# A change to a kernel

A Trainium2 kernel in raw Bass. Each change is traced through the code before it is run; then its result is given, and at the end why.

## The inputs

From the reference program:

~~~python
D_MODEL = 1024
BATCH = 1
SEQ = 512
DEPTH = 1
N_META = 16
BLOCK = 128
WINDOW = 128
PAD_FRONT = BLOCK - N_META
ATTN_HEADS = 8
ATTN_KV_HEADS = 2
HEAD_DIM = 64
ROPE_THETA = 10000.0
ATTN_Q_W = ATTN_HEADS * HEAD_DIM
ATTN_KV_W = ATTN_KV_HEADS * HEAD_DIM
GLA_HEADS = 4
GLA_KEY_DIM = 64
GLA_VAL_DIM = 128
GLA_K_W = GLA_HEADS * GLA_KEY_DIM
GLA_V_W = GLA_HEADS * GLA_VAL_DIM
GLA_GATE_RANK = 16
GLA_GATE_NORM = 16.0
GLA_CHUNK = 64
N_GROUPS = 4
EXPERTS_PER_GROUP = 8
EXPERT_TOP_K = 2
EXPERT_FF = 256
NORM_EPS = 1e-6
MASK_VALUE = -1e30
IN_WIDTHS = (ATTN_Q_W, ATTN_KV_W, ATTN_KV_W,
             GLA_K_W, GLA_K_W, GLA_V_W, GLA_V_W,
             GLA_GATE_RANK,
             D_MODEL, D_MODEL)
IN_TOTAL = sum(IN_WIDTHS)
kernel_name = "hybrid_swa_sink_gla_hmoe_meta"
_drawn_inputs = setup_inputs
def setup_inputs(seed: int = 0) -> dict:
    key = jax.random.key(seed)
    ks = jax.random.split(key, 20)
    f32 = jnp.float32
    def nrm(k, shape, scale):
        return jax.random.normal(k, shape, f32) * scale
    L = DEPTH
    E = EXPERTS_PER_GROUP
    return {
        "x": nrm(ks[0], (BATCH, SEQ, D_MODEL), 1.0),
        "meta_tokens": nrm(ks[1], (N_META, D_MODEL), 1.0),
        "norm1_w": 1.0 + nrm(ks[2], (L, D_MODEL), 0.02),
        "w_in": nrm(ks[3], (L, D_MODEL, IN_TOTAL), D_MODEL ** -0.5),
        "q_norm_w": 1.0 + nrm(ks[4], (L, HEAD_DIM), 0.02),
        "k_norm_w": 1.0 + nrm(ks[5], (L, HEAD_DIM), 0.02),
        "attn_sinks": nrm(ks[6], (L, ATTN_HEADS), 0.5),
        "gla_gate_up": nrm(ks[7], (L, GLA_GATE_RANK, GLA_K_W), GLA_GATE_RANK ** -0.5),
        "gla_gate_bias": nrm(ks[8], (L, GLA_K_W), 0.02),
        "gla_norm_w": 1.0 + nrm(ks[9], (L, GLA_VAL_DIM), 0.02),
        "w_attn_branch": nrm(ks[10], (L, ATTN_Q_W, D_MODEL), ATTN_Q_W ** -0.5),
        "w_gla_branch": nrm(ks[11], (L, GLA_V_W, D_MODEL), GLA_V_W ** -0.5),
        "w_out": nrm(ks[12], (L, D_MODEL, D_MODEL), D_MODEL ** -0.5),
        "norm2_w": 1.0 + nrm(ks[13], (L, D_MODEL), 0.02),
        "router_group": nrm(ks[14], (L, D_MODEL, N_GROUPS), D_MODEL ** -0.5),
        "router_expert": nrm(ks[15], (L, N_GROUPS, D_MODEL, E), D_MODEL ** -0.5),
        "expert_w_gate": nrm(ks[16], (L, N_GROUPS, E, D_MODEL, EXPERT_FF), D_MODEL ** -0.5),
        "expert_w_up": nrm(ks[17], (L, N_GROUPS, E, D_MODEL, EXPERT_FF), D_MODEL ** -0.5),
        "expert_w_down": nrm(ks[18], (L, N_GROUPS, E, EXPERT_FF, D_MODEL), EXPERT_FF ** -0.5),
    }
def setup_inputs(seed=0):
    import zlib
    import numpy as np
    out = dict(_drawn_inputs(seed))
    spreads = {}
    factors = {'q_norm_w': 8.0,
     'k_norm_w': 7.59,
     'attn_sinks': 8.0,
     'gla_gate_bias': 7.129,
     'gla_norm_w': 3.216,
     'norm2_w': 2.89}
    for name, (base, spread) in spreads.items():
        noise = np.random.default_rng([zlib.crc32(name.encode()), seed]).standard_normal(out[name].shape)
        drawn = base * np.exp(spread * noise) if base else spread * noise
        out[name] = __import__('jax').numpy.asarray(drawn.astype(out[name].dtype))
    for name, factor in factors.items():
        out[name] = (out[name] * factor).astype(out[name].dtype)
    return out
~~~

## The kernel

This version passes the check below. Parts that the changes do not touch are left out, as marked.

~~~python
from contextlib import ExitStack
import numpy as np
import concourse.bass as bass
from concourse import mybir
F32 = mybir.dt.float32
F32R = mybir.dt.float32r
BF16 = mybir.dt.bfloat16
U32 = mybir.dt.uint32
I32 = mybir.dt.int32
ALU = mybir.AluOpType
ACT = mybir.ActivationFunctionType
AX = mybir.AxisListType
D = 1024
T = 512
P = 128
NB = T // P
KT = D // P
# ... lines 18 to 21 left out
GC = 64
NCH = T // GC
RANK = 16
NG, EPG, FF = 4, 8, 256
NE = NG * EPG
# ... lines 27 to 30 left out
SLOT = 64
PAIRS = NE // 2
BODIES = PAIRS // 2
# ... lines 34 to 38 left out
DOWN_BANKS = ((4, 5), (6, 7))
ROWS_BANKS = (0, 1, 2, 3)
W_BANKS = (4, 7)
# ... lines 42 to 47 stand in the diff
KW = P + NM
CST = {}
_o = 0
for _n, _w in (("ident", 128), ("mask", 288), ("cc", NB * DH), ("ss", NB * DH), ("ccm", DH), ("ssm", DH),
               ("slots", SLOT), ("pad", LOGITS), ("att_mask", 128), ("tok", NB + 1)):
# ... lines 53 to 76 left out
    put("slots", np.tile(np.arange(1, SLOT + 1, dtype=np.float32), (P, 1)))
# ... lines 78 to 83 left out
class Banks:
    def __init__(self, tiles, full, free, families):
        self.tiles, self.full, self.free, self.families = tiles, full, free, families
        self.uses = [0] * len(tiles)
# ... lines 88 to 103 left out
    def get(self, name):
        return self.tiles[self.where[name][0]]
    def read(self, name):
        return self.free[self.where[name][0]]
    def emptied(self, name):
        b, n = self.where[name]
        return self.free[b], n
# ... lines 111 to 119 left out
CHUNKS = weight_chunks()
NCHUNK = len(CHUNKS)
# ... lines 122 to 126 left out
    kind = CHUNKS[c][0]
    if kind in ("gd", "kg", "vg", "kva"):
        return ("unit", c, "m")
    return ("unit", c, 1 if kind in ("qg", "ga", "gg") else 3)
def schedule():
# ... lines 132 to 151 left out
    pairs = [(b, i) for b in range(NB) for i in range(4)]
# ... lines 153 to 170 left out
    for n in range(4 * NB):
        s += [("unit", WO + n % 4, n // 4)] + ([("lo", 25)] if n == 0 else [])
        s += [("hT", n - 1)] if n >= 1 else []
# ... lines 174 to 182 stand in the diff
def layer_kernel(nc, x, meta_tokens, norm1_w, w_in, q_norm_w, k_norm_w, attn_sinks, gla_gate_up, gla_gate_bias,
                 gla_norm_w, w_attn_branch, w_gla_branch, w_out, norm2_w, router_rows, norm2_rows,
                 expert_w_gate, expert_w_up, expert_w_down, table, triangle, rows_hbm, out):
    with ExitStack() as ctx:
        def sb(name, shape, dt=F32):
            return ctx.enter_context(nc.sbuf_tensor(name, shape, dt))
        def sem(name):
            return ctx.enter_context(nc.semaphore(name))
# ... lines 191 to 193 left out
        norm2 = sb("norm2", [P, KT])
# ... lines 195 to 201 left out
        tri_r = sb("tri_r", [P, P], F32R)
        minus_half = sb("minus_half", [P, 16])
        ones = sb("ones", [P, P], F32R)
        stat = sb("stat", [P, 16])
        rstd = sb("rstd", [P, 16])
        def C(name, rows=P):
            a, b = CST[name]
            return cst[0:rows, a:b]
# ... lines 210 to 212 left out
        def at(name, offset, shape, dt=F32):
            size = int(np.prod(shape[1:])) * 4
            assert offset + size <= arena_size, (name, offset, size, arena_size)
            return nc.alloc_sbuf_tensor_at(name, shape, dt, offset=arena_start + offset)
        K1 = 1024
# ... lines 218 to 222 left out
        G = 82 * K1
# ... lines 224 to 226 left out
        mhi = at("mhi", 48 * K1, [P, KT, T], F32R)
        mlo = at("mlo", 64 * K1, [P, KT, T], F32R)
# ... lines 229 to 263 left out
        def more(name, shape, dt=F32):
            t = at(name, place[0], shape, dt)
            place[0] += (int(np.prod(shape[1:])) * (2 if dt == BF16 else 4) + 31) // 32 * 32
            return t
# ... lines 268 to 293 left out
        xs = [at(f"xs{i}", (8 + 4 * i) * K1, [P, D]) for i in range(2)]
        WE = arena_size - 96 * K1
# ... lines 296 to 303 left out
        b1 = more("b1", [P, NB, 12])
        chosen = more("chosen", [P, NB, NE], F32R)
        rank = more("rank", [P, NB, NE])
        n_round = more("n_round", [P, 12])
        rounds_i = more("rounds_i", [P, 1], I32)
        info = more("info", [P, NB, PAIRS, 8], BF16)
        row_no = more("row_no", [P, PAIRS], U32)
        row_block = more("row_block", [P, 2])
        pause = more("pause", [P, 9])
        pair_w = more("pair_w", [P, PAIRS])
        assert place[0] <= WE, (place[0] / K1, WE / K1)
# ... lines 315 to 333 stand in the diff
        banks = Banks(tiles, [sem(f"bank{i}_full") for i in range(8)], [sem(f"bank{i}_free") for i in range(8)],
                      {"unit": [0, 1, 2], "S": [3, 4], "T": [5, 6], "O": [7]})
# ... lines 336 to 384 left out
        s_ranked = sem("ranks_multiplied")
        s_router = sem("router_weighted")
        s_xs_loc = [sem(f"rows{b}_scaled") for b in range(NB)]
        s_sq2 = sem("residual_squares")
        s_m2 = sem("residual_means")
        s_r2 = sem("residual_rstd")
        s_xsd = [sem(f"rows{b}_stored") for b in range(NB)]
        s_rows0 = sem("gathered_rows_cleared")
        s_info = sem("token_values_ready")
        s_rexp = sem("router_exps")
        s_rdiff = sem("router_differences")
        s_choice = sem("experts_chosen")
# ... lines 397 to 402 stand in the diff
        s_tkm = sem2("row_numbers_multiplied")
        s_idx = sem2("row_numbers_ready")
        s_block = sem2("row_blocks_known")
        s_pw = sem("slot_weights_ready")
        s_seen = sem2("row_numbers_seen")
        s_xg = sem2("rows_gathered")
        s_xt = [sem(f"rows{g}_transposed") for g in range(4)]
        s_xgT = [sem(f"rows{g}_weighted") for g in range(4)]
        s_pwm = sem("slot_weights_multiplied")
# ... lines 412 to 416 left out
        s_ohTm = sem2("onehot_transposed")
# ... lines 418 to 424 left out
        s_add = [sem(f"scatter_bank{i}_added") for i in range(4)]
# ... lines 426 to 434 left out
        def w_view(t, c):
            kind, c0, n, kt = CHUNKS[c]
# ... lines 437 to 442 stand in the diff
            return (max(b - 1, 0) * KW, KW + P if b else KW)
        def head_before(n, k):
# ... lines 445 to 448 left out
            def link(ins):
                count[0] += 1
                ins.then_inc(s, 1)
                eng.wait_ge(s, count[0])
# ... lines 453 to 457 left out
        consts = [(cst[:, 0:P], table[:, 0:P]), (norm1_1[:, :], norm1_w), (cst[:, P:], table[:, P:]),
# ... lines 459 to 467 left out
                  (sinks[:, :], attn_sinks[0, :].partition_broadcast(P)),
                  (gate_up[0:RANK, :], gla_gate_up[0]), (gate_up[RANK:RANK + 1, :], gla_gate_bias),
# ... lines 470 to 475 stand in the diff
        def _(pe):
            def mm3(ps, lhi, llo, rhi, rlo, kt):
# ... lines 478 to 490 left out
            def first_outputs():
# ... lines 492 to 496 left out
                for ks in (range(KT - 1), (KT - 1,)):
# ... lines 498 to 502 left out
                    for i, (ps, wh, wl) in enumerate(pair):
# ... lines 504 to 506 left out
                        if ks[-1] == KT - 1:
                            last.then_inc(banks.done(("unit", WO + i, 0)), 1)
            pe.wait_ge(s_early, EARLY_DMAS * 16)
            pe.wait_ge(s_ones, 3)
            for step in SCHEDULE:
# ... lines 512 to 736 left out
                elif kind == "logit":
# ... lines 738 to 741 left out
                    pe.wait_ge(*banks.emptied(("hT", n)))
# ... lines 743 to 746 left out
                                                start=(k == 0), stop=(k == KT - 1))
                    if q == 3:
# ... lines 749 to 764 stand in the diff
                for b in range(NB):
# ... lines 766 to 781 stand in the diff
                def slot_values(j):
# ... lines 783 to 793 stand in the diff
                            last.then_inc(s_xt[g], 1)
                def expert_gate_up(i, s, f):
                    for k in range(KT):
                        for j in range(2):
                            last = nc.tensor.matmul(tiles[GU_BANK[s]][j * SLOT:(j + 1) * SLOT, f * FF:(f + 1) * FF],
                                                    xgT[:, k, s * P + j * SLOT:s * P + (j + 1) * SLOT], we[s][j][f][:, k, :],
# ... lines 800 to 813 left out
                def last_scatter(i, n):
# ... lines 815 to 825 left out
                    pe.wait_ge(s_ylo[1], n + 1)
                    for u in range(6):
                        add_rows(u, 1)
# ... lines 829 to 851 stand in the diff
                            pe.wait_ge(s_ohT[s], n + 1)
                        onehot_transposes()
                    pe.wait_ge(s_xgT[2], n + 1)
                    pe.wait_ge(s_xgT[3], n + 1)
                    pe.wait_ge(s_wgu[1], 64 * n + 64)
                    expert_gate_up(i, 1, 0)
                    for k in range(4):
                        pe.wait_ge(s_add[k], 2 * n + 1)
# ... lines 860 to 863 left out
                    elif i + 1 == BODIES:
                        for s in range(2):
                            pe.wait_ge(s_oh[s], n + 2)
                            slot_matmul(s, 0, 0, 2).then_inc(s_tkm[s], 1)
# ... lines 868 to 879 left out
                    elif i + 1 == BODIES:
                        for s in range(2):
                            pe.wait_ge(s_idx[s], n + 2)
# ... lines 883 to 890 left out
                    pe.wait_ge(s_wd[1], 32 * n + 32)
                    expert_down(1, 0)
# ... lines 893 to 898 stand in the diff
                        pe.wait_ge(s_ylo[s], n + 1)
                    for u in range(8):
                        b, half = u // 2, u % 2
                        if u >= 4:
                            pe.wait_ge(s_add[u % 4], 2 * n + 2)
                        cols_ = slice(half * 512, (half + 1) * 512)
                        for s in range(2):
                            for part in (y_hi, y_lo):
                                last = nc.tensor.matmul(tiles[SCATTER_BANKS[u % 4]][:, :], onehotT[i % 3][s][:, b, :],
                                                        part[s][:, cols_], start=(s == 0 and part is y_hi),
                                                        stop=(s == 1 and part is y_lo))
                        last.then_inc(s_sc[u % 4], 1)
        @block.sync
        def _(sp):
            def load_w(c):
# ... lines 914 to 920 stand in the diff
            for c in range(2):
                load_w(c)
            sp.dma_start(xm[:, :], meta_tokens).then_inc(s_meta, 16)
            for dst, src in consts[EARLY_DMAS:]:
                sp.dma_start(dst, src).then_inc(s_const, 16)
            for c in range(2, NCHUNK):
                load_w(c)
            def load(pair, s, gate_up, slots=(0, 1)):
                for j in slots:
                    e = pair * 2 + j
                    for i, w in ((0, expert_w_gate), (1, expert_w_up)) if gate_up else ((2, expert_w_down),):
                        src = w[0].rearrange("g e a n -> (g e) a n")[bass.ds(e, 1), :, :]
                        src = src.rearrange("o (p k) n -> p (o k) n", p=P) if gate_up else \
                            src.rearrange("o (k p) n -> p (o k) n", p=P)
                        sp.dma_start(we[s][j][i][:, :, :], src).then_inc((s_wgu if gate_up else s_wd)[s], 16)
            def reload(i, n):
                for s in range(2):
                    sp.wait_ge(s_gu[s], n)
                    load(2 * i + s, s, True)
                for s in range(2):
                    sp.wait_ge(s_down[s], n)
                    load(2 * i + s, s, False)
# ... lines 943 to 956 stand in the diff
                reload(i, i)
            sp.wait_ge(s_rounds, 1)
            rounds = sp.value_load(rounds_i[0:1, 0:1], min_val=1, max_val=T // SLOT)
            with sp.If(rounds > 1):
                with sp.Fori(1, rounds) as r:
                    with sp.Fori(0, BODIES) as i:
                        reload(i, r * BODIES + i)
            for u in range(2 * NB):
                b, cols_ = u // 2, slice(u % 2 * 512, (u % 2 + 1) * 512)
                sp.wait_ge(s_add[u % 4], rounds * (2 * BODIES) + u // 4)
                sp.dma_start(out[0, b * P:(b + 1) * P, cols_], h[:, b, cols_]).then_inc(s_out, 16)
            sp.wait_ge(s_out, 16 * 2 * NB)
        @block.scalar
        def _(act):
# ... lines 971 to 974 left out
            def squares(src, rows, width):
                if norms[0]:
# ... lines 977 to 982 stand in the diff
                                     accum_out=b1[:, b, 8:9]).then_inc(s_rexp, 1)
                nc.scalar.activation(b1[:, b, 9:10], b1[:, b, 7:8], ACT.Exp, scale=b1[:, b, 5:6]).then_inc(s_rexp, 1)
            for step in SCHEDULE:
                kind = step[0]
                if kind in ("prep", "hi"):
# ... lines 988 to 994 left out
                    if c == 1:
                        nc.scalar.activation(wh[:, :, 0:P], raw[:, :, 0:P], ACT.Copy).then_inc(s_half_hi, 1)
                        wh, raw = wh[:, :, P:CW], raw[:, :, P:CW]
                    nc.scalar.activation(wh, raw, ACT.Copy).then_inc(s_hi, 1)
# ... lines 999 to 1012 left out
                elif kind == "xT":
                    act.wait_ge(s_set, 1)
                    nc.scalar.activation(rstd[:, 15:16], stat[:, 15:16], ACT.Square)
                    for half in range(2):
                        act.wait_ge(*banks.filled(("norm1", half)))
                        nc.scalar.activation(norm1_b[:, half * 512:(half + 1) * 512], banks.get(("norm1", half))[:, :],
                                             ACT.Copy).then_inc(banks.read(("norm1", half)), 1)
# ... lines 1020 to 1131 left out
                elif kind == "PT":
# ... lines 1133 to 1142 left out
                    nc.scalar.activation(ptm[0][0:NM, :], ps[0:NM, 256:384], ACT.Copy).then_inc(banks.read(name), 1)
                elif kind in ("oT", "ogT"):
# ... lines 1145 to 1148 left out
                    nc.scalar.activation(dst[:, :, b * P:(b + 1) * P], ps, ACT.Copy).then_inc(s, 1)
                elif kind == "hT":
                    n = step[1]
                    q, b = n % 4, n // 4
                    if n in (0, 3):
                        act.wait_ge(s_lo, WO + (3 if n == 0 else 4))
# ... lines 1155 to 1157 left out
                    nc.scalar.activation(xnT[b % 2][:, 2 * q:2 * q + 2, :], banks.get(step)[:, 0:CW].rearrange("p (k t) -> p k t", k=2),
                                         ACT.Copy).then_inc(banks.read(step), 1)
                    if n >= 2:
                        act.wait_ge(s_sq2, n - 1)
                    nc.scalar.activation(square[n % 2][:, :], h[:, b, q * CW:(q + 1) * CW], ACT.Square,
                                         accum_out=b1[:, b, q:q + 1]).then_inc(s_sq2, 1)
# ... lines 1164 to 1187 stand in the diff
                def hidden_out(s, n):
                    act.wait_ge(s_hTm[s], n + 1)
                    nc.scalar.activation(hT[s][:, :, :].rearrange("p f t -> p (f t)"),
                                         tiles[H_BANK[s]][:, 0:2 * P], ACT.Copy).then_inc(s_hT[s], 1)
                for i in range(BODIES):
                    n = r * BODIES + i
                    for s in range(2):
                        act.wait_ge(s_gu[s], n + 1)
                        nc.scalar.activation(hs[s][:, :], tiles[GU_BANK[s]][:, 0:FF], ACT.Silu).then_inc(s_silu[s], 1)
                        if s == 0:
# ... lines 1198 to 1200 left out
                            if i + 2 < BODIES:
                                onehot_out(i + 2, r * BODIES + i + 2)
                            elif i + 1 == BODIES:
                                onehot_out(0, n + 1)
                    hidden_out(1, n)
                    for s in range(2):
                        act.wait_ge(s_down[s], n + 1)
# ... lines 1208 to 1213 stand in the diff
            norms = [0]
            def norm_mean(src, rows, groups, width):
                norms[0] += 1
# ... lines 1217 to 1222 left out
                nc.vector.tensor_scalar(mean, mean, 1.0 / width, EPS,
                                        ALU.mult, ALU.add).then_inc(s_mean2, 1)
            nc.vector.memset(stat[:, :], 1.0).then_inc(s_set, 1)
            nc.vector.memset(ones[:, :].bitcast(F32), 1.0).then_inc(s_ones, 1)
# ... lines 1227 to 1231 left out
            def bc(t, shape, axis=2):
                return t.unsqueeze(axis).to_broadcast(shape)
# ... lines 1234 to 1236 left out
            def weigh(b):
# ... lines 1238 to 1245 left out
                parts = info[:, b, :, 2:8].rearrange("p r (j t) -> p r j t", t=3)
# ... lines 1247 to 1250 left out
                nc.vector.tensor_tensor(parts[:, :, :, 2], rest, parts[:, :, :, 1], ALU.subtract).then_inc(s_info, 1)
            def row_number(j, m, s):
                dve.wait_ge(s_seen[s], m + 1)
                dve.wait_ge(s_tkm[s], m + 1)
                slots = tiles[W_BANKS[s]]
                nc.vector.tensor_scalar(row_block[:, s:s + 1], slots[:, 0:1], 2.0 * T, None, ALU.add).then_inc(s_block[s], 1)
                dve.wait_ge(s_block[s], m + 1)
                nc.vector.tensor_tensor(row_no[:, 2 * j + s:2 * j + s + 1], slots[:, 1:2], row_block[:, s:s + 1],
                                        ALU.add).then_inc(s_idx[s], 1)
            for step in SCHEDULE:
# ... lines 1261 to 1346 left out
                elif kind == "z":
# ... lines 1348 to 1372 left out
                    full = [P, 2 * NCH, GC]
# ... lines 1374 to 1475 left out
                elif kind in ("oT", "ogT"):
# ... lines 1477 to 1481 left out
                    cb = slice(b * P, (b + 1) * P)
                    nc.vector.tensor_tensor(dst[:, :, cb], banks.get(step)[:, :].rearrange("p (j t) -> p j t", j=4),
                                            hi[:, :, cb].bitcast(F32), ALU.subtract).then_inc(banks.read(step), 1)
                elif kind == "rstd":
# ... lines 1486 to 1488 left out
                    nc.vector.tensor_scalar(b1[:, b, 4:5], b1[:, b, 4:5], 1.0 / D, EPS, ALU.mult, ALU.add).then_inc(s_m2, 1)
                elif kind == "route":
                    b = step[1]
                    if b == 0:
                        tok = C("tok")
                        nc.vector.tensor_copy(info[:, :, :, 0], tok[:, 0:NB].unsqueeze(2).to_broadcast([P, NB, PAIRS]))
                        nc.vector.tensor_copy(info[:, :, :, 1], tok[:, NB:NB + 1].unsqueeze(2).to_broadcast([P, NB, PAIRS]))\
                            .then_inc(s_info, 1)
                    dve.wait_ge(*banks.filled(("logits", b)))
                    nc.vector.tensor_tensor(logits[:, b, :], banks.get(("logits", b))[:, 0:LOGITS], C("pad"),
                                            ALU.add).then_inc(banks.read(("logits", b)), 1)
# ... lines 1500 to 1508 left out
                    link(nc.vector.tensor_scalar(b1[:, b, 6:7], best[:, b, 0:1], best[:, b, 1:2], 1.0, ALU.is_equal, ALU.add))
                    first_of(NE, b1[:, b, 6:7], e_tmp[:, b, :], rank[:, b, :], second[:, b, :])
                    nc.vector.scalar_tensor_tensor(chosen[:, b, :], in_group[:, b, :], best[:, b, 1:2], second[:, b, :],
                                                   ALU.is_gt, ALU.add).then_inc(s_choice, 1)
                    dve.wait_ge(s_r2, b + 1)
                    link(nc.vector.tensor_scalar(b1[:, b, 6:7], group_max[:, b, 0:1], b1[:, b, 5:6], -1.0, ALU.mult, ALU.mult))
# ... lines 1515 to 1540 stand in the diff
            with dve.Fori(0, rounds) as r:
                def slot_weights(j):
                    if j == 0:
                        dve.wait_ge(s_pwm, r + 1)
                    for s in range(2):
                        if j:
                            row_number(j, r * BODIES + j, s)
                        dve.wait_ge(s_idx[s], r * BODIES + j + 1)
                        for half in range(2):
                            rows = slice(half * SLOT, (half + 1) * SLOT)
# ... lines 1551 to 1558 stand in the diff
                                                tiles[ROWS_BANKS[g]][:, :].rearrange("p (k t) -> p k t", k=4),
                                                bc(norm2[:, 4 * half:4 * half + 4], [P, 4, P]), ALU.mult).then_inc(s_xgT[g], 1)
                def next_onehots(j):
                    for s in range(2):
                        dve.wait_ge(s_ohTm[s], r * BODIES + j)
                    for s in range(2):
# ... lines 1565 to 1571 stand in the diff
                    for s in range(2):
                        dve.wait_ge(s_silu[s], n + 1)
                        nc.vector.scalar_tensor_tensor(hg[s][:, :], tiles[GU_BANK[s]][:, FF:2 * FF], pair_w[:, 2 * i + s:2 * i + s + 1],
                                                       hs[s][:, :], ALU.mult, ALU.mult).then_inc(s_hg[s], 1)
# ... lines 1576 to 1585 left out
                    elif i + 3 == BODIES:
                        for s in range(2):
                            dve.wait_ge(s_ohTm[s], r * BODIES + BODIES)
                        nc.vector.tensor_scalar(rank[:, :, :], rank[:, :, :], -float(SLOT), None, ALU.add).then_inc(s_rank, 1)
                        dve.wait_ge(s_rank, r + 3)
# ... lines 1591 to 1601 left out
                    for u in range(8):
                        b, half = u // 2, u % 2
                        cols_ = slice(half * 512, (half + 1) * 512)
                        dve.wait_ge(s_sc[u % 4], 2 * n + u // 4 + 1)
                        if u == 0:
                            for k in range(4):
                                dve.wait_ge(s_add[k], 2 * n + 1)
# ... lines 1609 to 1614 stand in the diff
            norms = [0]
            def tt(o, a, b, op=ALU.mult):
                return nc.gpsimd.tensor_tensor(o, a, b, op)
# ... lines 1618 to 1624 left out
            def rope(x_, cosw, sinw, xn, t, dst, rows, groups, done, count):
# ... lines 1626 to 1631 left out
                tt(dst, xn, t, ALU.add).then_inc(done, 1)
# ... lines 1633 to 1638 left out
            for step in SCHEDULE:
                kind = step[0]
                if kind == "xT":
                    pool.wait_ge(s_set, 2)
                    for b in range(NB):
                        pool.wait_ge(s_mean, b + 1)
                        tt(rstd[:, b:b + 1], stat[:, b:b + 1], minus_half[:, b:b + 1], ALU.pow).then_inc(s_rstd, 1)
                elif kind == "xm" and step[1] == 0:
                    pool.wait_ge(s_mean, NB + 1)
                    tt(rstd[0:NM, NB:NB + 1], stat[0:NM, NB:NB + 1], minus_half[0:NM, 0:1], ALU.pow).then_inc(s_rstd, 1)
# ... lines 1649 to 1655 left out
                    tt(tri_r[:, :], k_tok[:, 0, :], k_tok[:, 0, :]).then_inc(s_tri, 1)
# ... lines 1657 to 1700 left out
                elif kind == "rstd":
                    b = step[1]
                    if b == NB - 1:
                        pool.wait_ge(*banks.emptied(("unit", NCHUNK - 2, b)))
# ... lines 1705 to 1707 left out
                    tt(b1[:, b, 5:6], b1[:, b, 4:5], minus_half[:, 0:1], ALU.pow).then_inc(s_r2, 1)
            def gather(j, s, m):
                pool.wait_ge(s_idx[s], m + 1)
                tt(pause[:, 1 + s:2 + s], pause[:, 0:1], pause[:, 0:1], ALU.add).then_inc(s_seen[s], 1)
                nc.gpsimd.indirect_dma_start(out=xg[:, s, :], out_offset=None, in_=rows_hbm,
                                             in_offset=bass.IndirectOffsetOnAxis(ap=row_no[:, 2 * j + s:2 * j + s + 1], axis=0),
                                             bounds_check=T - 1, oob_is_err=False).then_inc(s_xg[s], 16)
# ... lines 1715 to 1722 stand in the diff
                for j in range(1, BODIES + 1):
                    m = r * BODIES + j
                    for s in range(2):
                        pool.wait_ge(s_xt[2 * s + 1], m)
                        c = (3 if j < BODIES else 5) + s
# ... lines 1728 to 1734 stand in the diff
        "expert_w_gate", "expert_w_up", "expert_w_down"]
def lay_out(inputs):
    inputs = {k: np.asarray(v) for k, v in inputs.items()}
    rows = np.zeros((P, KT, LOGITS), np.float32)
    rows[:, :, 0:NG] = inputs["router_group"][0].reshape(KT, P, NG).transpose(1, 0, 2)
    rows[:, :, 2 * NG:] = inputs["router_expert"][0].reshape(NG, KT, P, EPG).transpose(2, 1, 0, 3).reshape(P, KT, NE)
# ... lines 1741 to 1763 left out
~~~

## The check

Each version is built for the chip and then run in the instruction-level simulator with its race detector on. The run must end, and the outputs must be finite and agree with the reference within bounds. A version can fail by a data race, a semaphore race, a deadlock, NaN or inf, wrong values, a read of memory that it has not written, or a refusal by the build. The simulator fills memory that was never written with NaN and refuses most reads of bytes that still belong to an earlier tile.

## Change 1, to the kernel above

~~~diff
--- before.py
+++ after.py
@@ -42,6 +42,9 @@
 OH_BANK = (5, 6)
 SCATTER_BANKS = (4, 7, 5, 6)
 LAST_BANKS = (0, 1, 2, 3, 4, 5, 6, 7)
+PICK_BANKS = (1, 2, 3, 5)
+FIRST_FLIP_BANK = 6
+TOTAL_BANK = 0
 QA, KA, QG, KG, VG, RG, GD, GA, GG = 0, 512, 768, 1024, 1280, 1792, 2304, 2320, 3344
 LOGITS = 2 * NG + NE
 WO = 22
@@ -174,9 +177,13 @@
         s += [("rstd", (n - 4) // 4)] if n >= 4 and n % 4 == 0 else []
         s += [("logit", n - 2)] if n >= 2 else []
         s += [("rank", (n - 8) // 4)] if n >= 8 and n % 4 == 0 else []
+        s += [("pick", (n - 9) // 4)] if n >= 9 and n % 4 == 1 else []
+        s += [("rowhi", (n - 6) // 4)] if n >= 6 and n % 4 == 2 else []
+        s += [("rowlo", (n - 7) // 4)] if n >= 7 and n % 4 == 3 else []
         s += [("route", (n - 5) // 4)] if n >= 5 and n % 4 == 1 else []
         s += [("weigh", (n - 6) // 4)] if n >= 6 and n % 4 == 2 else []
-    s += [("hT", 15), ("rstd", 3), ("logit", 14), ("logit", 15), ("rank", 2), ("route", 3), ("rank", 3)]
+    s += [("rank", 2), ("hT", 15), ("pick", 2), ("rstd", 3), ("logit", 14), ("logit", 15)]
+    s += [("select", b) for b in range(3)] + [("route", 3), ("rowhi", 3), ("rank", 3), ("pick", 3), ("rowlo", 3), ("select", 3)]
     return s
 SCHEDULE = schedule()
 RG_ORDER = [step[1:] for step in SCHEDULE if step[0] == "unit" and CHUNKS[step[1]][0] == "rg"]
@@ -315,19 +322,21 @@
         square = [at(f"square{i}", G + int((96.5 + i) * K1), [P, CW]) for i in range(2)]
         place = [16 * K1]
         xg = more("xg", [P, 2, D])
+        xgT = more("xgT", [P, KT, 2 * P])
         onehot = more("onehot", [P, NB, 2 * P], BF16)
+        ident_b = more("ident_b", [P, P], BF16)
         onehotT = [[more(f"onehotT{i}{j}", [P, NB, P], F32R) for j in range(2)] for i in range(3)]
         hs = [more(f"hs{i}", [P, FF]) for i in range(2)]
         hg = [more(f"hg{i}", [P, FF]) for i in range(2)]
         hT = [more(f"hT{i}", [P, 2, P]) for i in range(2)]
-        xgT = more("xgT", [P, KT, 2 * P])
         y_hi = [more(f"y_hi{i}", [P, D], F32R) for i in range(2)]
         y_lo = [more(f"y_lo{i}", [P, D], F32R) for i in range(2)]
-        ident_b = more("ident_b", [P, P], BF16)
         assert place[0] <= 80 * K1, place[0] / K1
         we = [[[at(f"w{n}{s}{j}", WE + (3 * (2 * s + j) + i) * 8 * K1, shape)
                 for i, (n, shape) in enumerate((("gate", [P, KT, FF]), ("up", [P, KT, FF]), ("down", [P, 2, D])))]
                for j in range(2)] for s in range(2)]
+        onehot_r = at("onehot_r", WE + 40 * K1, [P, NB, 2 * P], F32R)
+        assert WE + 44 * K1 <= G + 48 * K1
         def view(t, rows, groups):
             return t[0:rows, 0:groups * DH].rearrange("p (g d) -> p g d", d=DH)
         tiles = [ctx.enter_context(nc.psum_tensor(f"bank{i}", [P, 512], F32)) for i in range(8)]
@@ -397,6 +406,12 @@
         s_rounds = sem("rounds_known")
         s_ident = sem("identity_copied")
         s_rank = sem("ranks_moved")
+        s_rowhi = sem("rows_hi")
+        s_rowlo = sem("rows_lo")
+        s_ohr = sem("first_onehots_built")
+        s_cast = sem("first_onehots_cast")
+        s_total = sem("totals_multiplied")
+        s_pick = [sem(f"rows_picked{i}") for i in range(4)]
         def sem2(name):
             return [sem(f"{name}{i}") for i in range(2)]
         s_oh = sem2("onehot_built")
@@ -437,6 +452,8 @@
             return t[:, 0:kt * n].rearrange("p (k n) -> p k n", k=kt)
         def split(t, c, own):
             return own if c == 0 else w_view(t[split_buffer(c)], c)
+        def by_chunk(b):
+            return h[:, b, :].rearrange("p (c k) -> p k c", k=KT)
         def q_heads(b, g):
             return q_tok[:, b, :].rearrange("p (i g d) -> p g i d", g=2, d=DH)[:, g, :, :]
         def keys(b):
@@ -470,6 +487,7 @@
                   (norm2_r[:, :], norm2_rows), (router[:, :, :], router_rows),
                   (k_tok[:, 0, :], triangle)]
         assert len(consts) == CONST_DMAS
+        first_flipped = [tiles[FIRST_FLIP_BANK][:, s * 2 * P:(s + 1) * 2 * P].bitcast(BF16) for s in range(2)]
         flipped = [tiles[k][:, 0:2 * P].bitcast(BF16) for k in OH_BANK]
         block = ctx.enter_context(nc.Block())
         @block.tensor
@@ -749,16 +767,37 @@
                         last.then_inc(banks.done(("logits", b)), 1)
                 elif kind == "rank":
                     b = step[1]
-                    pe.wait_ge(s_choice, b + 1)
-                    if b == 0:
+                    if b:
+                        pe.wait_ge(s_ohr, b)
+                    else:
                         pe.wait_ge(s_tri, 1)
                         rank_ps = banks.take(pe, "O", "rank")
-                    nc.tensor.matmul(rank_ps[:, b * NE:(b + 1) * NE], tri_r[:, :], chosen[:, b, :], start=(b == 0), stop=False)
-                    later = NB - b
-                    last = nc.tensor.matmul(rank_ps[:, (b + 1) * NE:(NB + 1) * NE].rearrange("p (a e) -> p a e", e=NE), ones[:, :],
-                                            chosen[:, b:b + 1, :].to_broadcast([P, later, NE]), start=False, stop=(b == NB - 1))
+                    for a in range(b):
+                        nc.tensor.matmul(rank_ps[:, b * NE:(b + 1) * NE], ones[:, :], chosen[:, a, :], start=(a == 0), stop=False)
+                    pe.wait_ge(s_choice, b + 1)
+                    nc.tensor.matmul(rank_ps[:, b * NE:(b + 1) * NE], tri_r[:, :], chosen[:, b, :],
+                                     start=(b == 0), stop=True).then_inc(s_ranked, 1)
                     if b == NB - 1:
-                        last.then_inc(s_ranked, 1)
+                        pe.wait_ge(banks.free[TOTAL_BANK], banks.uses[TOTAL_BANK])
+                        for a in range(NB):
+                            last = nc.tensor.matmul(tiles[TOTAL_BANK][:, 0:NE], ones[:, :], chosen[:, a, :],
+                                                    start=(a == 0), stop=(a == NB - 1))
+                        last.then_inc(s_total, 1)
+                elif kind == "select":
+                    b = step[1]
+                    if b == 0:
+                        for k in PICK_BANKS:
+                            pe.wait_ge(banks.free[k], banks.uses[k])
+                    for part, t in enumerate((mhi, mlo)):
+                        pe.wait_ge(s_rowlo if part else s_rowhi, b + 1)
+                        pe.wait_ge(s_ohr, b + 1)
+                        for g in range(4):
+                            for j in range(2):
+                                last = nc.tensor.matmul(tiles[PICK_BANKS[g]][:, j * 2 * P:(j + 1) * 2 * P],
+                                                        t[:, 2 * g + j, b * P:(b + 1) * P], onehot_r[:, b, :],
+                                                        start=(b == 0 and part == 0 and j == 0), stop=(b == NB - 1 and part == 1 and j == 1))
+                            if b == NB - 1 and part == 1:
+                                last.then_inc(s_pick[g], 1)
             def oh(s, b):
                 return onehot[:, b, s * P:(s + 1) * P]
             def slot_matmul(s, j, a, z):
@@ -766,16 +805,15 @@
                     last = nc.tensor.matmul(tiles[W_BANKS[s]][:, a:z], oh(s, b), info[:, b, 2 * j + s, a:z],
                                             start=(b == 0), stop=(b == NB - 1))
                 return last
-            def onehot_transposes():
+            def onehot_transposes(into=flipped):
                 for s in range(2):
                     for b in range(NB):
-                        last = nc.tensor.transpose(flipped[s][:, b * P:(b + 1) * P], oh(s, b), ident_b[:, :])
+                        last = nc.tensor.transpose(into[s][:, b * P:(b + 1) * P], oh(s, b), ident_b[:, :])
                     last.then_inc(s_ohTm[s], 1)
-            for s in range(2):
-                pe.wait_ge(s_oh[s], 1)
-                slot_matmul(s, 0, 0, 2).then_inc(s_tkm[s], 1)
+            pe.wait_ge(s_cast, 2)
             pe.wait_ge(s_ident, 1)
-            onehot_transposes()
+            pe.wait_ge(banks.free[FIRST_FLIP_BANK], banks.uses[FIRST_FLIP_BANK])
+            onehot_transposes(first_flipped)
             pe.wait_ge(s_rounds, 1)
             rounds = pe.value_load(rounds_i[0:1, 0:1], min_val=1, max_val=T // SLOT)
             with pe.Fori(0, rounds) as r:
@@ -783,11 +821,13 @@
                     for s in range(2):
                         pe.wait_ge(s_oh[s], r * BODIES + j + 1)
                         slot_matmul(s, j, 0, 8).then_inc(s_tkm[s], 1)
-                def row_transposes(j, pairs=(0, 1)):
-                    for s in pairs:
-                        pe.wait_ge(s_xg[s], 16 * (r * BODIES + j) + 16)
+                def row_transposes(j):
+                    for s in range(2):
+                        pe.wait_ge(s_xg[s], 16 * (r * BODIES + j))
                         for half in range(2):
                             g = 2 * s + half
+                            if j == BODIES:
+                                pe.wait_ge(s_add[g], (r + 1) * (2 * BODIES))
                             for k in range(4):
                                 c = (4 * half + k) * P
                                 last = nc.tensor.transpose(tiles[ROWS_BANKS[g]][:, k * P:(k + 1) * P], xg[:, s, c:c + P], ident)
@@ -829,23 +869,26 @@
                     for u in (6, 7):
                         for s in range(2):
                             add_rows(u, s)
-                pe.wait_ge(s_info, NB + 1)
-                for k in range(4):
-                    pe.wait_ge(s_add[k], r * (2 * BODIES) + 1)
-                for s in range(2):
-                    pe.wait_ge(s_idx[s], r * BODIES + 1)
-                    last = slot_matmul(s, 0, 2, 8)
-                last.then_inc(s_pwm, 1)
-                row_transposes(0, (0,))
+                def first_slot_weights():
+                    pe.wait_ge(s_xgT[2], r * BODIES + 1)
+                    pe.wait_ge(s_xgT[3], r * BODIES + 1)
+                    pe.wait_ge(s_info, NB + 1)
+                    for k in range(4):
+                        pe.wait_ge(s_add[k], r * (2 * BODIES) + 1)
+                    for s in range(2):
+                        pe.wait_ge(s_idx[s], r * BODIES + 1)
+                        last = slot_matmul(s, 0, 2, 8)
+                    last.then_inc(s_pwm, 1)
                 for i in range(BODIES):
                     n = r * BODIES + i
                     pe.wait_ge(s_xgT[0], n + 1)
                     pe.wait_ge(s_xgT[1], n + 1)
                     pe.wait_ge(s_wgu[0], 64 * n + 64)
                     expert_gate_up(i, 0, 0)
+                    if i == 0:
+                        first_slot_weights()
                     expert_gate_up(i, 0, 1).then_inc(s_gu[0], 1)
                     if i == 0:
-                        row_transposes(0, (1,))
                         pe.wait_ge(s_pw, n + 1)
                         slot_values(1)
                         for s in range(2):
@@ -893,6 +936,7 @@
                     expert_down(1, 1).then_inc(s_down[1], 1)
                     if i + 1 == BODIES:
                         last_scatter(i, n)
+                        row_transposes(i + 1)
                         continue
                     row_transposes(i + 1)
                     for s in range(2):
@@ -914,7 +958,7 @@
                 if c >= 2:
                     sp.wait_ge(s_lo, c - 1)
                 sp.dma_start(w_view(wraw[c % 2], c), w_source(c)).then_inc(s_w[c % 2], 16)
-            for started in (s_rank, *s_seen, *s_add):
+            for started in (s_rank, *s_seen, *s_seen, *s_add, *s_xt, *s_idx, *s_tkm, *s_oh):
                 sp.sem_inc(started, 1)
             for b in range(NB):
                 sp.dma_start(h[:, b, :], x[0, b * P:(b + 1) * P, :]).then_inc(s_x[b], 16)
@@ -943,14 +987,16 @@
             sp.wait_ge(s_mlo, KT)
             load(0, 0, True)
             load(0, 0, False, (0,))
-            for b in range(NB):
+            def store_rows(b):
                 sp.wait_ge(s_xs_loc[b], 1)
                 sp.dma_start(rows_hbm[b * P:(b + 1) * P, :], xs[b % 2][:, :]).then_inc(s_xsd[b], 16)
-            sp.wait_ge(*banks.emptied(("unit", NCHUNK - 1, NB - 1)))
-            load(1, 1, True, (0,))
-            for s in range(2):
-                sp.wait_ge(s_xg[s], 16)
-            load(1, 1, True, (1,))
+            for b in range(NB - 1):
+                store_rows(b)
+            sp.wait_ge(*banks.emptied(("unit", WO + 1, NB - 1)))
+            load(1, 1, True)
+            store_rows(NB - 1)
+            sp.wait_ge(s_pick[3], 1)
+            sp.wait_ge(s_cast, 2)
             load(0, 0, False, (1,))
             load(1, 1, False)
             with sp.Fori(1, BODIES) as i:
@@ -977,6 +1023,13 @@
                     act.wait_ge(s_mean2, norms[0])
                 norms[0] += 1
                 nc.scalar.activation(n_sq[0:rows, 0:width], src, ACT.Square).then_inc(s_square, 1)
+            def scaled_rows(b):
+                if b >= 2:
+                    act.wait_ge(s_xsd[b - 2], 16)
+                act.wait_ge(s_r2, b + 1)
+                nc.scalar.activation(xs[b % 2][:, :].rearrange("p (k c) -> p c k", k=KT),
+                                     h[:, b, :].rearrange("p (c k) -> p c k", k=KT), ACT.Copy,
+                                     scale=b1[:, b, 5:6]).then_inc(s_xs_loc[b], 1)
             def exps(b):
                 act.wait_ge(s_rdiff, b + 1)
                 nc.scalar.activation(group[:, b, 3, :], logits[:, b, 0:NG], ACT.Exp, scale=b1[:, b, 5:6], bias=b1[:, b, 6:7],
@@ -1164,24 +1217,38 @@
                     if n == 4 * NB - 1:
                         nc.scalar.activation(ident_b[:, :], ident, ACT.Copy).then_inc(s_ident, 1)
                 elif kind == "rstd":
-                    b = step[1]
-                    if b >= 2:
-                        act.wait_ge(s_xsd[b - 2], 16)
+                    if step[1] < NB - 1:
+                        scaled_rows(step[1])
+                elif kind == "rowhi":
+                    b = step[1]
+                    if b == NB - 1:
+                        act.wait_ge(s_ohr, b)
+                        nc.scalar.activation(onehot[:, 0:b, :], onehot_r[:, 0:b, :].bitcast(F32), ACT.Copy).then_inc(s_cast, 1)
                     act.wait_ge(s_r2, b + 1)
-                    nc.scalar.activation(xs[b % 2][:, :].rearrange("p (k c) -> p c k", k=KT),
-                                         h[:, b, :].rearrange("p (c k) -> p c k", k=KT), ACT.Copy,
-                                         scale=b1[:, b, 5:6]).then_inc(s_xs_loc[b], 1)
+                    nc.scalar.activation(mhi[:, :, b * P:(b + 1) * P], by_chunk(b), ACT.Copy,
+                                         scale=b1[:, b, 5:6]).then_inc(s_rowhi, 1)
                 elif kind == "weigh":
                     exps(step[1])
             exps(NB - 1)
+            act.wait_ge(s_ohr, NB)
+            nc.scalar.activation(onehot[:, NB - 1, :], onehot_r[:, NB - 1, :].bitcast(F32), ACT.Copy).then_inc(s_cast, 1)
+            for s in range(2):
+                for k in range(4, KT):
+                    act.wait_ge(s_pick[k // 2], 1)
+                    last = nc.scalar.activation(xgT[:, k, s * P:(s + 1) * P],
+                                                tiles[PICK_BANKS[k // 2]][:, (k % 2) * 2 * P + s * P:(k % 2) * 2 * P + (s + 1) * P],
+                                                ACT.Copy, scale=norm2[:, k:k + 1])
+                last.then_inc(s_xgT[2 * s + 1], 1)
             act.wait_ge(s_rexp, 2 * NB)
             nc.scalar.activation(group[:, NB - 1, 3, 0:1], b1[:, NB - 1, 9:10], ACT.Silu)
-            def onehot_out(j, m):
+            def onehot_out(j, m, out_of=flipped):
                 for s in range(2):
                     act.wait_ge(s_ohTm[s], m + 1)
-                    nc.scalar.activation(onehotT[j % 3][s][:, :, :].rearrange("p b t -> p (b t)"), flipped[s],
+                    nc.scalar.activation(onehotT[j % 3][s][:, :, :].rearrange("p b t -> p (b t)"), out_of[s],
                                          ACT.Copy).then_inc(s_ohT[s], 1)
-            onehot_out(0, 0)
+            act.wait_ge(s_ohTm[1], 1)
+            onehot_out(0, 0, first_flipped)
+            scaled_rows(NB - 1)
             act.wait_ge(s_rounds, 1)
             rounds = act.value_load(rounds_i[0:1, 0:1], min_val=1, max_val=T // SLOT)
             with act.Fori(0, rounds) as r:
@@ -1208,6 +1275,12 @@
                         for half in range(2):
                             nc.scalar.activation(y_hi[s][:, half * 512:(half + 1) * 512],
                                                  tiles[DOWN_BANKS[s][half]][:, :], ACT.Copy).then_inc(s_yhi[s], 1)
+                for g in (1, 3):
+                    act.wait_ge(s_xt[g], (r + 1) * BODIES + 1)
+                    for k in range(4, KT):
+                        last = nc.scalar.activation(xgT[:, k, g // 2 * P:(g // 2 + 1) * P],
+                                                    tiles[ROWS_BANKS[g]][:, (k - 4) * P:(k - 3) * P], ACT.Copy, scale=norm2[:, k:k + 1])
+                    last.then_inc(s_xgT[g], 1)
         @block.vector
         def _(dve):
             link = chain(dve, s_dve)
@@ -1515,26 +1588,46 @@
                     nc.vector.tensor_tensor(b1[:, b, 7:8], best[:, b, 1:2], best[:, b, 0:1], ALU.subtract).then_inc(s_rdiff, 1)
                 elif kind == "weigh":
                     weigh(step[1])
+                elif kind == "pick":
+                    b = step[1]
+                    dve.wait_ge(s_ranked, b + 1)
+                    ps = banks.get("rank")
+                    moved = nc.vector.scalar_tensor_tensor(rank[:, b, :], ps[:, b * NE:(b + 1) * NE], 1.0,
+                                                           chosen[:, b, :].bitcast(F32), ALU.add, ALU.mult)
+                    if b < NB - 1:
+                        link(moved)
+                    else:
+                        moved.then_inc(s_rank, 1)
+                        dve.wait_ge(s_rank, 2)
+                    full = [P, 4, SLOT]
+                    nc.vector.tensor_tensor(onehot_r[:, b, :].rearrange("p (e t) -> p e t", e=4),
+                                            C("slots").unsqueeze(1).to_broadcast(full), bc(rank[:, b, 0:4], full),
+                                            ALU.is_equal).then_inc(s_ohr, 1)
+                elif kind == "rowlo":
+                    b = step[1]
+                    dve.wait_ge(s_rowhi, b + 1)
+                    cb = slice(b * P, (b + 1) * P)
+                    nc.vector.scalar_tensor_tensor(mlo[:, :, cb], by_chunk(b), b1[:, b, 5:6], mhi[:, :, cb].bitcast(F32),
+                                                   ALU.mult, ALU.subtract).then_inc(s_rowlo, 1)
             def build_onehot(j, s):
                 full = [P, NB, 2, SLOT]
                 nc.vector.tensor_tensor(onehot[:, :, s * P:(s + 1) * P].rearrange("p b (e t) -> p b e t", e=2),
                                         C("slots").unsqueeze(1).unsqueeze(1).to_broadcast(full),
                                         rank[:, :, 4 * j + 2 * s:4 * j + 2 * s + 2].unsqueeze(3).to_broadcast(full),
                                         ALU.is_equal).then_inc(s_oh[s], 1)
-            dve.wait_ge(s_ranked, 1)
-            ps = banks.get("rank")
-            nc.vector.scalar_tensor_tensor(rank[:, :, :], ps[:, 0:NB * NE].rearrange("p (b e) -> p b e", e=NE), 1.0,
-                                           chosen[:, :, :].bitcast(F32), ALU.add, ALU.mult).then_inc(s_rank, 1)
-            dve.wait_ge(s_rank, 2)
-            build_onehot(0, 0)
-            link(nc.vector.tensor_reduce(n_round[:, 0:1], ps[:, NB * NE:(NB + 1) * NE], AX.X, ALU.max))
-            build_onehot(0, 1)
+            dve.wait_ge(s_total, 1)
+            link(nc.vector.tensor_reduce(n_round[:, 0:1], tiles[TOTAL_BANK][:, 0:NE], AX.X, ALU.max))
             link(nc.vector.tensor_scalar(n_round[:, 4:4 + T // SLOT], C("slots")[:, 0:T // SLOT], float(SLOT), n_round[:, 0:1],
                                          ALU.mult, ALU.is_lt))
-            row_number(0, 0, 0)
             link(nc.vector.tensor_reduce(n_round[:, 1:2], n_round[:, 4:4 + T // SLOT], AX.X, ALU.add))
             nc.vector.tensor_scalar(rounds_i[:, :], n_round[:, 1:2], 1.0, None, ALU.add).then_inc(s_rounds, 1)
-            row_number(0, 0, 1)
+            for s in range(2):
+                for g in range(2):
+                    dve.wait_ge(s_pick[g], 1)
+                    picked = tiles[PICK_BANKS[g]][:, :].rearrange("p (k t) -> p k t", k=2)[:, :, s * P:(s + 1) * P]
+                    last = nc.vector.tensor_tensor(xgT[:, 2 * g:2 * g + 2, s * P:(s + 1) * P], picked,
+                                                   bc(norm2[:, 2 * g:2 * g + 2], [P, 2, P]), ALU.mult)
+                last.then_inc(s_xgT[2 * s], 1)
             weigh(NB - 1)
             dve.wait_ge(s_rounds, 1)
             rounds = dve.value_load(rounds_i[0:1, 0:1], min_val=1, max_val=T // SLOT)
@@ -1551,8 +1644,8 @@
                             last = nc.vector.tensor_reduce(pair_w[rows, 2 * j + s:2 * j + s + 1],
                                                            tiles[W_BANKS[s]][rows, 2 + 3 * half:5 + 3 * half], AX.X, ALU.add)
                     last.then_inc(s_pw, 1)
-                def rows_weighted(j):
-                    for g in range(4):
+                def rows_weighted(j, parts=range(4)):
+                    for g in parts:
                         s, half = g // 2, g % 2
                         dve.wait_ge(s_xt[g], r * BODIES + j + 1)
                         nc.vector.tensor_tensor(xgT[:, 4 * half:4 * half + 4, s * P:(s + 1) * P],
@@ -1565,7 +1658,6 @@
                         build_onehot(j, s)
                 slot_weights(0)
                 next_onehots(1)
-                rows_weighted(0)
                 for i in range(BODIES):
                     n = r * BODIES + i
                     dve.wait_ge(s_pw, n + 1)
@@ -1609,6 +1701,7 @@
                         bank = LAST_BANKS[u] if i + 1 == BODIES else SCATTER_BANKS[u % 4]
                         nc.vector.tensor_tensor(h[:, b, cols_], h[:, b, cols_], tiles[bank][:, :],
                                                 ALU.add).then_inc(s_add[u % 4], 1)
+                rows_weighted(BODIES, (0, 2))
         @block.gpsimd
         def _(pool):
             link = chain(pool, s_pool)
@@ -1715,8 +1808,6 @@
             pool.wait_ge(s_rows0, 1)
             for b in range(NB):
                 pool.wait_ge(s_xsd[b], 16)
-            for s in range(2):
-                gather(0, s, 0)
             pool.wait_ge(s_rounds, 1)
             rounds = pool.value_load(rounds_i[0:1, 0:1], min_val=1, max_val=T // SLOT)
             with pool.Fori(0, rounds) as r:
@@ -1728,7 +1819,7 @@
                         tt(pause[:, c:c + 1], pause[:, 0:1], pause[:, 0:1], ALU.add)
                         gather(j % BODIES, s, m)
             for s in range(2):
-                pool.wait_ge(s_xg[s], rounds * (16 * BODIES) + 16)
+                pool.wait_ge(s_xg[s], rounds * (16 * BODIES))
                 tt(pause[:, 7 + s:8 + s], pause[:, 0:1], pause[:, 0:1], ALU.add)
 _INS = ["x", "meta_tokens", "norm1_w", "w_in", "q_norm_w", "k_norm_w", "attn_sinks", "gla_gate_up", "gla_gate_bias",
         "gla_norm_w", "w_attn_branch", "w_gla_branch", "w_out", "norm2_w", "router_rows", "norm2_rows",
~~~

### Trace

1. Hunks in order.
- Constants: pick banks (1,2,3,5), flip bank 6, total bank 0.
- Schedule: new steps pick, rowhi, rowlo, select; new tail order.
- SBUF: `xgT` and `ident_b` move; `onehot_r` is laid at WE+40K.
- Six semaphore families are added, plus `by_chunk` and `first_flipped`.
- PE: per-block ranks, totals, selects, first transposes into bank 6, `row_transposes(BODIES)` at the round's end, `first_slot_weights` moved after the first half gate.
- SP: more initial increments; loads and stores reordered.
- ACT: `scaled_rows`, rowhi, casts, upper half of `xgT`, round-end weighting.
- DVE: pick, rowlo, totals, lower half of `xgT`, `rows_weighted(BODIES,(0,2))`.
- Pool: first gathers removed, final count lowered.

2. Ranks in bank 7. For b=2, PE adds ones×chosen 0 and 1, then the triangle. `start=(a==0)` clears the written bits of the whole bank, but the Trainium skill's PSUM page says data stays, and columns 0..63 are already complete. Does PE write block b+1 while DVE reads block b? `pe.wait_ge(s_ohr, b)` requires the one-hot of b-1, built after that read. The bank collision is closed.

3. Totals: the four ones-products land in bank 0, columns 0..31, after `free[0] >= uses[0]`; DVE reads them after `s_total`. These are the same sums the old fifth column group held.

4. Values of the selection. `mhi[token,k,b*P+c]` holds h[c*8+k]·rstd. The product with `onehot_r` gives [c, slot], which is `xgT[:,k,slot]`; the weights use "(p k)", so d=8p+k agrees. Bank g holds k=2g and 2g+1 at columns 0 and 256. Only the j=0 product of b=0, part 0 has start; j=1 finds cleared bits and overwrites, then both accumulate. `onehot_r` has experts 0..3 at 64 columns each, equal to `build_onehot(0,s)`. Both matmul operands are F32R, and hi plus lo keeps precision.

5. Reuse of `mhi`/`mlo`. Rowhi b waits `s_r2 >= b+1`, which needs the squares of all four quarters of h block b, hence all four output units of b. Units of other blocks read other columns. Rowlo follows `s_rowhi`. The tail overlay (hs[1] reaches 48.25K, hg, hT, y) is first written after `s_gu`, which follows every select on the in-order PE.

6. Deadlock in the tail? PE: rank 2 (needs pick 1, route 2), hT 15, logits 14 and 15, selects 0..2 (need pick 2, rowlo 2), rank 3 (route 3), select 3. DVE: pick 2 needs only rank 2; route 3 needs the logits already issued; pick 3 needs rank 3; rowlo 3 needs rowhi 3. ACT: rowhi 3 needs `s_ohr` 3 and `s_r2` 4. Select 0 waits for the pick banks to be emptied; any logits there are drained by their own route steps, which wait on no select. No cycle appears.

7. Pick-bank reads against the first gate matmul. PE writes `GU_BANK[0]` after `s_xgT[0]` and `[1]`, while DVE may still read banks 1 and 2, and ACT 3 and 5, for s=1. Is `GU_BANK[0]` among them? Its definition is in left-out lines. Bank 0 would be safe: the DVE total read precedes `s_xgT[0]`. Bank 5 or 6 is unlikely, since the old one-hot copy there was not ordered with this write. Bank 1 cannot be ruled out by a printed line. Before anything further, `first_slot_weights` waits `s_xgT[2]` and `[3]`.

8. Bank 6. The two halves are 256 fp32 words each, 512 bf16 each. ACT waits `s_ohTm[1]` before reading either half, so PE is finished. Later transposes wait `s_ohT[s] >= n+1`.
Banks 4 and 7: PE waited `s_cast` 2, hence `s_ohr` 4, after DVE's last rank read.

9. Counters with the added starts. `s_xt`: starts at 1; pool at m=1 passes; transposes 1 gives 2, and DVE waits 2. At j=BODIES the count becomes BODIES+1, which both DVE and ACT await. `s_seen` starts at 2, so `row_number` m=1 passes and gather 1 makes 3. `s_tkm`, `s_idx`, `s_oh` start at 1 and m=1 waits for 2. `s_xg`: gather m brings it to 16m, which matches `16 * (r * BODIES + j)` and the final `rounds * (16 * BODIES)`. `s_rank`: one from SP and one from pick 3 gives 2. Waits for 1 cannot be met by the engines' later increments, since those lie behind the waiting work.

10. `s_xgT[1]` now gets increments from ACT and DVE. DVE's j=1 waits `s_xt[1] >= 2`, issued after PE saw `s_xgT[1] >= 1`. ACT's round-end increment waits `s_xt[1]` at (r+1)·BODIES+1, after PE saw the previous value. The increments are ordered.

11. Round end. `s_add` after all adds is 1+2·BODIES·(r+1). The wait for 2·BODIES·(r+1) leaves at most unit g+4 outstanding, in bank g+4; unit g in bank g is drained. `xgT` is overwritten after the last gate matmuls. The next round needs `s_xgT` at BODIES+1, which is reached. The extra rows of the last round read `xg`, cleared under `s_rows0` and gathered.

12. `onehot`: next build for j=1 follows `s_pwm` and `s_ohTm`, so the moved slot weights read the right one-hot. `xs[1]` is rewritten after `s_xsd[1]`. `h` block 3 is read by `scaled_rows(3)` before ACT's bodies, which any scatter add depends on.

13. Weight loads. `onehot_r` overlays we[0][1][2] (WE+40K..44K); SP waits `s_pick[3]` and `s_cast` 2, covering PE's and ACT's last reads. `load(1,1,True)` now waits only for WO+1, block 3, and fills WE+48K..64K and WE+72K..88K. Does WO+2 or WO+3 live there? The assert gives WE at most G+4K, and `square` at G+96.5K fits the arena, so these loads sit within about G+50K..G+92K. Pool waits for `NCHUNK - 2` late in its rstd step, which hints that WO+2 is in the low area around `xg`; the buffer lines are left out. `load(1,1,False)` reaches `square`, but follows the ACT cast.

14. The moved `xgT` (24K..32K), `onehot` (32K) and `ident_b` (34K) are first written after hT 15's filled wait or later, hence after unit 15. Growth is nil, as the same tiles are reordered. ACT's `norm2[:, k:k+1]` is a legal pointer scale.

15. Weighing: no printed line fails. The riskiest accesses are the first gate matmul against pick reads, closed if `GU_BANK[0]` is 0, and the earlier load of we[1]. From the moved slot weights on, `pe.wait_ge(s_xgT[2], r * BODIES + 1)` and `pe.wait_ge(s_xgT[3], r * BODIES + 1)` together close the pick banks. A pass is forecast, with a data race as the alternative.

Verdict before the run: it passes the check (chance of passing: 77 in 100).

### Result

The version deadlocked.

~~~text
DeadlockException: Deadlock detected!
simulate(): machine quiescent with 10 timeline(s) still parked — deadlock:
  Core 0: DVE waits for an instruction of its own.
  The program has branches, so an instruction said to be still to come may never run.
  Core 0: DVE is stuck at I-6831 (TensorTensor, kernel.py:1331): row_blocks_known0 (Sem205) is 1 and must be >= 2. DVE I-6829 (TensorScalarPtr, kernel.py:1329) adds 1 on each pass of its loop, and DVE is stuck in that loop at I-6831; 7 more instructions would add to it.
  Core 0: ACT is stuck at I-5573 (Activation, kernel.py:1257): hidden_transposed0 (Sem227) is 0 and must be >= 1. PE I-3208 (Matmult, kernel.py:844) would add 1, but comes 10 instructions after I-3195, where PE is stuck; 7 more instructions would add to it.
  Core 0: PL is stuck at I-7581 (TensorTensor, kernel.py:1710): row_numbers_ready0 (Sem203) is 1 and must be >= 2. DVE I-6831 (TensorTensor, kernel.py:1331) would add 1, but DVE is stuck at it; 7 more instructions would add to it.
  Core 0: SP is stuck at I-7758 (FusedRegOps, just before kern
~~~

## Trying a fix

DVE is parked in `row_number`: `row_blocks_known0` is 1 and must be at least 2. `slot_weights(1)` calls `row_number(1, 1, s)` in round 0; it adds 1 to `s_block[s]`, then waits for `m + 1`, which is 2. Before the change `row_number(0, 0, s)` supplied the first unit; the change removes both calls. It seeds `s_idx`, `s_tkm` and `s_seen` in the SP's `started` loop for the same calls, but not `s_block`, which step 9 also leaves out. Pool's `row_numbers_ready0` at 1 follows, since DVE would raise it at the stuck instruction; ACT waits on a stopped PE, likely for the same reason. The SP line is cut. The repair can supply one unit per `s_block` semaphore; the `started` loop keeps every `m + 1` wait intact. Each member of the pair has the same slip. The other printed counters of the removed `row_number` calls are seeded.

~~~diff
--- before.py
+++ after.py
@@ -959,5 +959,5 @@
                     sp.wait_ge(s_lo, c - 1)
                 sp.dma_start(w_view(wraw[c % 2], c), w_source(c)).then_inc(s_w[c % 2], 16)
-            for started in (s_rank, *s_seen, *s_seen, *s_add, *s_xt, *s_idx, *s_tkm, *s_oh):
+            for started in (s_rank, *s_seen, *s_seen, *s_add, *s_xt, *s_idx, *s_tkm, *s_oh, *s_block):
                 sp.sem_inc(started, 1)
             for b in range(NB):
~~~

With one unit from SP, the first `row_number` brings each `s_block` to 2, as its wait asks, and every later call adds one more. DVE's next increment comes after that wait, so the seed brings no semaphore race. The risk is a second fault behind the first: the round-end transposes and weighting, the buffer of the early `load(1, 1, True)`, or the pick-bank reads, all resting partly on left-out lines. A pass is more likely than not. Chance of passing: 72 in 100.

The patched version passed the check.

The run confirms the missing unit on `s_block` as the only fault the check shows. The patched version was not run on a chip. The patch cures it and gives up nothing; `dve.wait_ge(s_block[s], m)` without the seed would also do. "for the same calls" is false of two counters: `slot_matmul(s, 0, 0, 2)` raised `s_tkm`, and `gather(0, s, 0)` raised `s_seen`. The try rested partly on left-out lines for the buffers: the check found no fault there, but the printed code alone does not show why.

## Why change 1 failed

The rule that decides the case is that a wait never ends if its target exceeds every count that can be reached without getting past it. Here the only increments stand in the function that waits. The Trainium skill's page on debugging hangs lists unsatisfiable semaphore waits as a cause, so a chip would hang too. Before the change, the calls peeled off ahead of the loop kept the count level with `m + 1`. With the seed, the wait still needs DVE's own m-th increment, so it still orders the `row_block` write before its read.

The trace in hindsight. Step 9 went wrong. It recounted "the added starts" by walking the families SP increments, and so covered `s_xt`, `s_seen`, `s_tkm`, `s_idx`, `s_oh` and others. `s_block` is not among those starts and was not counted. "`s_seen` starts at 2, so `row_number` m=1 passes" is false: the printed body has three waits, and the step accounts for those on `s_seen` and `s_tkm` but not for the third, on `s_block`.

Step 1 left out the removal of `row_number(0, 0, 0)` and `row_number(0, 0, 1)`. Listing what those calls increment, and following the body of the first remaining call to its end, shows the stop before any run.

Step 6 found no cycle, but covered only the tail of the schedule and never reached the first loop trip. A wait short by one increment needs no cycle. Step 15 then said "no printed line fails", which is false, and named only a data race as the alternative. The patched version passed, so neither of the accesses it called riskiest failed the check.

To carry over. When a change removes a peeled first call and makes up its semaphore counts by initial increments, list every increment inside the removed call and compare each with the waits at the first remaining index. Starting from the list of added increments misses the one that was forgotten.
